# A change to a kernel

A Trainium2 kernel in raw Bass. Each change is traced through the code before it is run; then its result is given, and at the end why.

## The inputs

From the reference program:

~~~python
D_MODEL = 1024
BATCH = 1
SEQ = 256
DEPTH = 2
GRID_W = 64
CTX_LEN = 256
NORM_EPS = 1e-6
RW_HEAD_DIM = 64
RW_DIM = D_MODEL // 2
RW_HEADS = RW_DIM // RW_HEAD_DIM
RW_LORA_W = 32
RW_LORA_A = 32
RW_LORA_G = 96
RW_GN_EPS = 64e-5
RW_COLS = 3 * RW_DIM + 2 * RW_LORA_W + 2 * RW_LORA_A + RW_LORA_G
RW_SPLITS = (RW_DIM, 2 * RW_DIM, 3 * RW_DIM, 3 * RW_DIM + 2 * RW_LORA_W, 3 * RW_DIM + 2 * RW_LORA_W + 2 * RW_LORA_A)
MB_HEAD_DIM = 64
MB_DIM = D_MODEL // 2
MB_HEADS = MB_DIM // MB_HEAD_DIM
MB_GROUPS = 2
MB_STATE = 128
MB_CONV = 5
MB_CHUNK = 128
MB_XBC = MB_DIM + 2 * MB_GROUPS * MB_STATE
MB_COLS = MB_DIM + MB_XBC + 2 * MB_HEADS
MB_SPLITS = (MB_DIM, MB_DIM + MB_XBC)
MIX_IN = RW_COLS + MB_COLS
MIX_OUT = RW_DIM + MB_DIM
NA_HEAD_DIM = 64
NA_HEADS = D_MODEL // NA_HEAD_DIM
NA_KH = 8
NA_KW = 16
NA_QB = 16
NA_KB = 32
D_FF = 2816
N_EXPERTS = 8
TOP_K = 2
CONV_WIDTH = 3
D_CONV = 512
N_DIFF_HEADS = 4
DIFF_QK_DIM = 64
DIFF_V_DIM = 128
N_FOURIER_GROUPS = 8
def setup_inputs(seed=0):
    out = dict(first_inputs(seed))
    for name, value in second_inputs(seed + 1).items():
        if name != "x":
            out[name + "_2"] = value
    return out
def setup_inputs(seed=0):
    import zlib
    import numpy as np
    out = dict(_drawn_inputs(seed))
    spreads = {}
    factors = {'rw_w_up': 5.039,
     'rw_k_k': 2.896,
     'rw_k_a': 2.956,
     'rw_gn_w': 5.097,
     'rw_gn_b': 19.76,
     'mb_conv_b': 4.258,
     'mb_d': 4.603,
     'mb_norm_w': 2.811,
     'na_rpb': 27.257,
     'moe_router_b': 17.977,
     'ctx_2': 3.707,
     'ada_b_2': 5.807,
     'lambda_qk_2': 8.0,
     'subln_g_2': 8.0}
    for name, (base, spread) in spreads.items():
        noise = np.random.default_rng([zlib.crc32(name.encode()), seed]).standard_normal(out[name].shape)
        drawn = base * np.exp(spread * noise) if base else spread * noise
        out[name] = jnp.asarray(drawn.astype(out[name].dtype))
    for name, factor in factors.items():
        out[name] = (out[name] * factor).astype(out[name].dtype)
    return out
~~~

## The kernel

This version passes the check below. Parts that the changes do not touch are left out, as marked.

~~~python
import math
from contextlib import ExitStack
import numpy as np
import concourse.bass as bass
from concourse import mybir
F32 = mybir.dt.float32
ALU = mybir.AluOpType
ACT = mybir.ActivationFunctionType
AX = mybir.AxisListType
P = 128
D = 1024
KT = D // P
TC = 256
TL = 256
T = TC + TL
NCH = T // P
CTX, LAT = slice(0, TC), slice(TC, T)
SEQS = (CTX, LAT)
RMS_EPS, LN_EPS, GN_EPS, SUBLN_EPS = 1e-6, 1e-6, 64e-5, 1e-5
RW = 512
# ... lines 21 to 26 left out
FT = FF // P
# ... lines 28 to 36 left out
MRING, MCOLS, PART = 14, 1408, 352
# ... lines 38 to 41 left out
RING = 6
SLOT = FT * P
# ... lines 44 to 67 left out
COL, NCOL = offsets(COLUMNS)
ROW, NROW = offsets(ROWS)
CONSTS = [("ident", 128), ("mean", 128), ("head", 128), ("upper", 128), ("upper_in", 128),
          ("lower", 128), ("lower_in", 128), ("diag16", 128), ("off32", 128), ("off64", 128),
          ("off128", 128), ("decay_f", 258), ("decay_b", 258), ("cs128", 256), ("dft_c", 512),
          ("dft_s", 512), ("cos", 256), ("sin", 256), ("turn", 128), ("win", 64), ("out_win", 64),
          ("first", 64), ("ones", 128), ("count", 128), ("heads", 128), ("one", 64)]
CO, NCONST = offsets(CONSTS)
EARLY = CO["head"]
# ... lines 77 to 82 stand in the diff
def constants():
    i = np.arange(P)[:, None]
    t = np.arange(P)[None, :]
    c = {}
    c["ident"] = i == t
    c["mean"] = np.full((P, P), 1.0 / D)
# ... lines 89 to 106 left out
    norm = 1 / math.sqrt(TL * P)
    c["dft_c"] = (norm * np.cos(ang)).reshape(2, P, TL).transpose(1, 0, 2).reshape(P, 512)
    c["dft_s"] = (-norm * np.sin(ang)).reshape(2, P, TL).transpose(1, 0, 2).reshape(P, 512)
    half = 16
# ... lines 111 to 130 left out
def plan_slots(w):
    slots, first = [], {}
    def add(name, source, k0, kt, cols):
        first[name] = len(slots)
        for n0, width in cols:
            src = source[k0:k0 + kt * P, n0:n0 + width].rearrange("(k p) n -> p k n", p=P)
            slots.append((kt, width, src))
    def by(start, n, width=256):
# ... lines 139 to 167 left out
class Counts:
# ... lines 169 to 172 left out
    def did(self, engine, *names):
        self.count[engine] = self.count.get(engine, 0) + 1
        for name in names:
            assert (engine, name) not in self.values, (engine, name)
            self.values[engine, name] = self.count[engine]
        return 1
    def at(self, engine, name):
        return 1 if self.known is None else self.known[engine, name]
    def now(self, engine):
        return self.count[engine]
# ... lines 183 to 187 left out
def build(nc, w, out, counts, stop="end"):
    did, at, now = counts.did, counts.at, counts.now
    PE, AC, VE, GP = "tensor", "scalar", "vector", "gpsimd"
    PEM, ACM, VEM = "tensor, experts", "scalar, experts", "vector, experts"
    slots, first = plan_slots(w)
    with ExitStack() as ctx:
# ... lines 194 to 196 left out
        def sem(name):
            return ctx.enter_context(nc.semaphore(name))
        def cut(t, start, *dims):
            n = int(np.prod(dims))
            ap = t[:, start:start + n]
            if len(dims) == 2:
                ap = ap.rearrange("p (a b) -> p a b", a=dims[0])
            if len(dims) == 3:
                ap = ap.rearrange("p (a b c) -> p a b c", a=dims[0], b=dims[1])
            if len(dims) == 4:
                ap = ap.rearrange("p (a b c d) -> p a b c d", a=dims[0], b=dims[1], c=dims[2])
            return ap
        consts, cols, rows = sb("consts", NCONST), sb("cols", NCOL), sb("rows", NROW)
        h_t, a_t, mix_t = sb("h", KT * T), sb("a", KT * T), sb("mix", KT * T)
        hT, aT, mix = (cut(t, 0, KT, T) for t in (h_t, a_t, mix_t))
        ring_t = sb("ring", RING * SLOT)
        csil = cut(sb("csil", 32), 0, 2, KT, 2)
        mods = cut(sb("mods", 384), 0, 192, 2)
        gs = cut(sb("gs", 128), 0, 8, KT, 2)
        tmpA, tmpB = sb("tmpA", T), sb("tmpB", T)
        small = sb("small", 800)
        arena = sb("arena", 15872)
        bank = [ctx.enter_context(nc.psum_tensor(f"bank{b}", [P, 512], F32))[:, :] for b in range(8)]
        def const(name, width=128):
            return consts[:, CO[name]:CO[name] + width]
        def col(name, k, n=1):
            return cols[:, COL[name] + k:COL[name] + k + n]
        def row(name, n):
            return rows[:, ROW[name]:ROW[name] + n]
        def mod(block, layer, piece, k, s):
            return mods[:, 96 * block + 48 * layer + 8 * piece + k, s:s + 1]
        ident = const("ident")
        cols_in, h_in, consts_in, loaded = (sem(n) for n in ("cols_in", "h_in", "consts_in", "loaded"))
        more_in = sem("more_in")
        ada_in = [sem(f"ada_in{k}") for k in range(KT)]
        ada_more = sem("ada_more")
        w_full = [sem(f"w_full{i}") for i in range(RING)]
        pe_done, act_done, vec_done = sem("pe_done"), sem("act_done"), sem("vec_done")
        pool_done = sem("pool_done")
        pe_moe, ac_moe, ve_moe = sem("pe_moe"), sem("ac_moe"), sem("ve_moe")
        chunk_full = [sem(f"chunk_full{i}") for i in range(CHUNKS)]
        m_full = [sem(f"m_full{i}") for i in range(MRING)]
        router_in = sem("router_in")
        router_w = cut(sb("router", 64), 0, KT, NE)
        block_info = ctx.enter_context(nc.sbuf_tensor("block_info", [1, 16], mybir.dt.int32))[:, :]
        ctx2_in, bias_in, up_in, again_in, stored = (
# ... lines 243 to 256 stand in the diff
        xt = cut(arena, 8256, NCH, RW)
        bt = cut(arena, 10304, NCH, 256)
        zg = cut(arena, 11328, NCH, RW)
# ... lines 260 to 262 left out
        dec_t, mt_t = mix_t[:, 0:1024], mix_t[:, 1024:2048]
        dec, mt = cut(mix_t, 0, 8, P), cut(mix_t, 1024, 8, P)
        xd2, st_m = tmpA, tmpB
        dt_raw, dtv, a_tok, cs, ecs, sp1 = (cut(small, 64 * i, NCH, 2, 8) for i in range(6))
        a_neg, etot, dcs = small[:, 384:400], small[:, 400:408], small[:, 408:416]
        ss_m, rs_m = cut(small, 416, NCH, 2), cut(small, 424, NCH, 2)
# ... lines 269 to 319 left out
        ROWS_BANK, TURNED_BANK = 6, 7
# ... lines 321 to 347 left out
        which, w_pick, info = cut(small, 444, EXTRA, 16), cut(small, 524, EXTRA, 16), small[:, 604:620]
# ... lines 349 to 366 left out
        MODULATED = {0: (0, 0, 0), 1: (0, 0, 3), 2: (0, 1, 0), 3: (0, 1, 3), 5: (1, 0, 0),
                     7: (1, 0, 3), 9: (1, 1, 0), 11: (1, 1, 3), 13: (1, 0, 0)}
        GS = {0: 0, 1: 1, 2: 2, 3: 3, 5: 4, 7: 5, 9: 6, 11: 7, 13: 4}
        AFFINE = {6: 0, 8: 8, 10: 16, 12: 24}
        CENTRED = {st: hT if st == 13 else aT for st in (5, 6, 7, 8, 9, 10, 11, 12, 13)}
        SQUARES = {st: aT if st in (0, 1, 2, 4) else mix for st in range(14)}
# ... lines 373 to 375 left out
        def _(sy):
            ada_src = w["w_ada"][0].rearrange("(k p) n -> p k n", p=P)
            sy.dma_start(cols, w["cols"]).then_inc(cols_in, 16)
# ... lines 379 to 386 stand in the diff
                else:
                    sy.wait_ge(vec_done, at(VE, ("norm", 0, KT - 1)))
                k, n0 = 2 * (u % 4), ADA_COLS * (1 + u // 4)
                sy.dma_start(ada_pair, ada_src[:, k:k + 2, n0:n0 + ADA_COLS]).then_inc(ada_more, 16)
# ... lines 391 to 397 stand in the diff
            def chunk_in(i):
                n, half = i // 2, i % 2
                b, layer = LATER[n // ADA]
                if i >= CHUNKS:
                    sy.wait_ge(vec_done, at(VE, ("chunk", i - CHUNKS)))
                src = w[("w_ada", "ada_w_2")[b]][layer].rearrange("(k p) n -> p k n", p=P)
                n0 = 256 * (n % ADA)
                sy.dma_start(chunk[i % CHUNKS], src[:, 4 * half:4 * half + 4, n0:n0 + 256]
# ... lines 406 to 410 left out
                    return -2
                return FT + s - first["ffn2"] if first["ffn2"] <= s < first["qkv"] else -1
            chunks_in = 0
# ... lines 414 to 419 stand in the diff
                    sy.dma_start(router_w, w["moe_router_w"][0].rearrange("(k p) n -> p k n", p=P)
                                 ).then_inc(router_in, 16)
                if s == first["rkv"] + RING:
# ... lines 423 to 436 left out
                if s == first["ffn"]:
# ... lines 438 to 442 left out
                    sy.wait_ge(pe_done, at(PE, ("yr turned", 3)))
# ... lines 444 to 450 left out
                if s == first["qkv"] + RING:
                    sy.wait_ge(pe_done, at(PE, ("ffn out", KT - 1)))
                    sy.wait_ge(vec_done, at(VE, ("chunk", 2 * len(GROUP_OF) - 1)))
                    sy.dma_start(rb.rearrange("p h n -> p (h n)"), w["bias"]).then_inc(bias_in, 16)
                if s == first["moe"]:
                    for old in range(s - RING, s):
                        sy.wait_ge(pe_done, at(PE, ("slot", old)))
# ... lines 458 to 460 left out
                    def block_in(e, expert):
                        one = bass.ds(expert, 1)
                        for i in range(ITEMS):
# ... lines 464 to 466 left out
                            if i < 32:
                                k, n0 = i % 16 // 2, MCOLS * (i // 16)
                                src = w["moe_w3" if i % 2 else "moe_w1"][0]
                                src = src[one, k * P:k * P + P, n0:n0 + MCOLS]
                            else:
                                p, c = DOWN[i - 32]
                                f0 = MCOLS * p + P * c
                                src = w["moe_w2"][0][one, f0:f0 + P, :]
                                dst = dst[:, 0:D]
                            src = src.rearrange("e p n -> p (e n)")
                            sy.dma_start(dst, src).then_inc(m_full[i % MRING], 16)
# ... lines 478 to 498 left out
        def _(pe):
            mm = nc.tensor.matmul
            def full(s):
                pe.wait_ge(w_full[s % RING], filled(s))
                return slot(s)
# ... lines 504 to 521 left out
            def normed(st, k):
                pe.wait_ge(act_done, at(AC, ("norm", st, k, 1)))
            def product(name, s0, n_slots, rhs, sl, banks, before, of=None, then=None):
                n = sl.stop - sl.start
                j = 0
                for s in range(s0, s0 + n_slots):
                    ws = full(s)
                    for t in range(2):
# ... lines 530 to 532 left out
                        for k in range(KT):
                            if j == 0 and of is not None:
                                normed(of, k)
                            i = mm(bank[b][:, 0:n], ws[:, k, t * P:t * P + P], rhs[:, k, sl],
                                   start=(k == 0), stop=(k == KT - 1))
                        marks = [(name, j)] + ([("slot", s)] if t else [])
# ... lines 539 to 542 left out
                if then is not None:
                    then(j - 1)
            def ada_tiles(k, ws, first_k, last_k):
                for t in range(4):
# ... lines 547 to 552 stand in the diff
                for q in range(4):
                    i = mm(bank[6][:, 8 * q:8 * q + 8], ada_rows[:, q * P:q * P + P], pick,
                           start=True, stop=True, skip_group_check=True)
                i.then_inc(pe_done, did(PE, ("ada turned", r)))
            def ada_pair_tiles(u):
                if u == 4:
                    pe.wait_ge(act_done, at(AC, ("ada rows", 1)))
                pe.wait_ge(ada_more, 16 * (u + 1))
                for i in range(2):
                    k = 2 * (u % 4) + i
                    ins = ada_tiles(k, ada_pair[:, i, :], k == 0, k == KT - 1)
                ins.then_inc(pe_done, did(PE, ("ada pair", u)))
            pe.wait_ge(consts_in, 16)
# ... lines 566 to 594 stand in the diff
                for m in range(sources):
                    i = nc.tensor.transpose(bank[b][:, m * P:m * P + P], src(m), ident)
                i.then_inc(pe_done, did(PE, name))
            def rkv_tile(n, ks=range(KT)):
                s, m = first["rkv"] + n // 2, 96 if RKV[n] == 13 else P
                ws = full(s)
                for k in ks:
                    i = mm(bank[RKV_BANK[n]][0:m, :], ws[:, k, n % 2 * P:n % 2 * P + m], aT[:, k, :],
                           start=(k == 0), stop=(k == KT - 1), skip_group_check=True)
                if k == KT - 1:
                    i.then_inc(pe_done, did(PE, ("rkv", n), *([("slot", s)] if n % 2 else [])))
            def turned_x(c):
# ... lines 607 to 614 stand in the diff
            pe.wait_ge(act_done, at(AC, ("xb", 5)))
            turned_b(0)
            turned_b(1)
            pe.wait_ge(act_done, at(AC, ("xb", 7)))
            for g in range(2):
                for c in range(NCH):
                    cs_ = slice(c * P, c * P + P)
# ... lines 622 to 641 left out
            for d in range(2):
                for step in range(NCH):
# ... lines 644 to 664 left out
                    if u == 6:
                        pe.wait_ge(vec_done, at(VE, ("mods", 1)))
# ... lines 667 to 701 left out
            pe.wait_ge(vec_done, at(VE, ("mods", 2)))
            rkv_tile(11)
            def upwards(n):
# ... lines 705 to 712 left out
                for d in range(2):
                    ws, as_ = slice(32 * d, 32 * d + 32), slice(64 + 32 * d, 96 + 32 * d)
# ... lines 715 to 799 left out
            def bridge(u, lv, p):
                if p == 0:
                    pe.wait_ge(vec_done, at(VE, ("bm", u, lv)))
                pe.wait_ge(vec_done, at(VE, (("T8 turned", u, p), ("Tm turned", u, 0, p), ("Tm", u, 1, p))[lv]))
# ... lines 804 to 814 left out
            for u, (d, c, pg) in enumerate(UNITS):
# ... lines 816 to 819 left out
                for p in range(2):
                    pe.wait_ge(act_done, at(AC, ("E2", u, p)))
                    grown("T2", u, p, half_of(ED, 1, p, 0), 0)
                    pe.wait_ge(vec_done, at(VE, ("E2 turned", u, p)))
                    squared("E4", u, p, 1)
                for p in range(2):
# ... lines 826 to 828 left out
                    pe.wait_ge(vec_done, at(VE, ("E4 turned", u, p)))
# ... lines 830 to 902 left out
            def mix_part(j, ks):
                sl = first["mix_out"] + j // 2
                ws = full(sl)
                for k in ks:
                    src = mix[:, k, :] if k < 4 else ym_t[:, k - 4, :]
# ... lines 908 to 911 left out
                if ks[-1] == 3:
                    i.then_inc(pe_done, did(PE, ("mix out", j), *([("slot", sl)] if j % 2 else [])))
# ... lines 914 to 928 left out
            def sum_up(g):
                for q in QUADS_OF[g]:
                    of, m = q // 6, q % 6
                    if of and m == 0:
                        pe.wait_ge(act_done, at(AC, ("later rows", of - 1)))
# ... lines 934 to 940 left out
            def turn_later(g):
                if g in LAYER_AT:
                    of = LAYER_AT.index(g)
                    pe.wait_ge(act_done, at(AC, ("later rows", of)))
# ... lines 945 to 947 left out
            for j in range(FT):
                for i_, kind in enumerate(("ffn1", "ffn3")):
                    s = first[kind, j // 2]
                    ws = full(s)
# ... lines 952 to 959 left out
                    i.then_inc(pe_done, did(PE, (kind, "tile", j), *([("slot", s)] if t else [])))
# ... lines 961 to 965 left out
            for n in range(KT):
                s = first["ffn2"] + n
                ws = full(s)
# ... lines 969 to 989 left out
            for half in range(4):
                s = first["qkv"] + 8 + half
                ws = full(s)
# ... lines 993 to 1061 left out
            ws = router_w
# ... lines 1063 to 1109 left out
            def expert_block(e, mark):
# ... lines 1111 to 1121 left out
                for p in range(2):
                    for k in range(KT):
                        ws = [landed(16 * p + 2 * k + i) for i in range(2)]
# ... lines 1125 to 1142 left out
                for n, (p, c) in enumerate(DOWN):
                    ws = landed(32 + n)
# ... lines 1145 to 1160 left out
                    if n == 14:
# ... lines 1162 to 1168 left out
                        i.then_inc(pe_moe, mark(PEM, "gates turned"))
# ... lines 1170 to 1185 left out
            def context_keys(j):
                ws = full(first["kv2"] + j // 2)
# ... lines 1188 to 1193 left out
            def context_values(c):
                for half in range(2):
                    ws = full(first["kv2"] + 2 + half)
# ... lines 1197 to 1209 left out
            def turn(n):
                src = k2[:, n, LAT] if n < 4 else q2[:, n - 4, :]
# ... lines 1212 to 1216 left out
            for j in range(4):
                s = first["kv2"] + j // 2
                ws = full(s)
# ... lines 1220 to 1226 left out
                i.then_inc(pe_done, did(PE, ("k2", j), *([("slot", s)] if j % 2 else [])))
            for n in range(4):
                half, c = n // 2, 2 + n % 2
                s = first["kv2"] + 2 + half
                ws = full(s)
# ... lines 1232 to 1235 left out
                i.then_inc(pe_done, did(PE, ("v2", n), *([("slot", s)] if c == 3 else [])))
# ... lines 1237 to 1290 left out
            def mlp(i, st):
# ... lines 1292 to 1298 left out
                for n in range(KT):
                    if n >= 2:
                        pe.wait_ge(vec_done, at(VE, (("mlp", i), n - 2)))
                    for half in range(2):
                        s = first["mlp2", i, n, half]
                        ws = full(s)
# ... lines 1305 to 1307 left out
                        j.then_inc(pe_done, did(PE, ("slot", s), *([(("mlp", i), n)] if half else [])))
# ... lines 1309 to 1345 left out
        def _(ac):
            act = nc.scalar.activation
            def square(st, sl, k):
                src = CENTRED[st] if st in CENTRED else hT
                act(SQUARES[st][:, k, sl], src[:, k, sl], ACT.Square
# ... lines 1351 to 1355 left out
            def root(st, sl):
                n = sl.stop - sl.start
                ac.wait_ge(vec_done, at(VE, ("var", st)))
                act(tmpB[:, 0:n], tmpA[:, 0:n], ACT.Sqrt).then_inc(act_done, did(AC, ("sqrt", st)))
            def centred_squares(st, sl):
                for k in range(KT):
                    ac.wait_ge(vec_done, at(VE, ("centre", st, k)))
# ... lines 1363 to 1373 stand in the diff
                    for s in range(2):
                        if SEQS[s].start < sl.start or SEQS[s].stop > sl.stop:
                            continue
                        dst, bias = aT, 0.0
                        if st in MODULATED:
                            scale, bias = gs[:, GS[st], k, s:s + 1], mod(*MODULATED[st], k, s)
                        elif st in AFFINE:
                            dst = hT
                            scale = col("ln_g_2", AFFINE[st] + k)
                            bias = col("ln_b_2", AFFINE[st] + k)
                        else:
                            dst, scale = hT, col("norm_final", k)
                        src = hT if st == 13 else aT
                        act(dst[:, k, SEQS[s]], src[:, k, SEQS[s]], ACT.Identity, bias=bias,
                            scale=scale).then_inc(act_done, did(AC, ("norm", st, k, s)))
            def copy(name, dst, src, scale=1.0):
                act(dst, src, ACT.Copy, scale=scale).then_inc(act_done, did(AC, name))
            def ada_rows_out(r):
                copy(("ada rows", r), ada_rows, bank[7][0:98, :])
            ac.wait_ge(cols_in, 16)
            for i, name in enumerate(("c_ctx", "c", "c_ctx_2", "c_2")):
                act(csil[:, i // 2, :, i % 2], col(name, 0, 8), ACT.Silu
                    ).then_inc(act_done, did(AC, ("cond", i)))
# ... lines 1397 to 1406 stand in the diff
                copy(("xbc", j), xpad[:, j, :, 2:TC + 2],
                     bank[j % 2].rearrange("p (s t) -> p s t", s=2))
            for j in range(2):
                xbc_copy(j)
            ac.wait_ge(vec_done, at(VE, "dt_raw"))
            flat = small[:, 320:384]
            act(flat, small[:, 0:64], ACT.Abs).then_inc(act_done, did(AC, "abs"))
            ac.wait_ge(act_done, now(AC))
            act(flat, flat, ACT.Exp, scale=-1.0).then_inc(act_done, did(AC, "exp abs"))
            ac.wait_ge(act_done, now(AC))
            act(flat, flat, ACT.Ln, bias=1.0).then_inc(act_done, did(AC, "ln"))
            act(a_neg, row("mb_a_log", 16), ACT.Exp).then_inc(act_done, did(AC, "a_neg"))
            for j in range(2, 8):
                xbc_copy(j)
            for j in range(8):
                ac.wait_ge(vec_done, at(VE, ("conv", j)))
                act(xb[:, j, :], xb[:, j, :], ACT.Silu).then_inc(act_done, did(AC, ("xb", j)))
# ... lines 1424 to 1436 left out
            act(small[:, 256:320], small[:, 192:256], ACT.Exp).then_inc(act_done, did(AC, "ecs"))
            for u in range(8):
# ... lines 1439 to 1448 left out
                if u % 4 == 3:
                    ac.wait_ge(pe_done, at(PE, ("ada pair", u)))
                    ada_rows_out(1 + u // 4)
            ac.wait_ge(vec_done, at(VE, "kk var"))
            act(kk_var, kk_var, ACT.Sqrt).then_inc(act_done, did(AC, "kk root"))
# ... lines 1454 to 1459 left out
            act(small[:, 424:432], small[:, 416:424], ACT.Sqrt).then_inc(act_done, did(AC, "rs_m"))
            def in_context(n):
# ... lines 1462 to 1465 left out
                for d in range(2):
                    ac.wait_ge(act_done, at(AC, ("ic", d, n)))
                    act(kd[d][:, n, :], ic[d][:, n, :], ACT.Identity, bias=less_ka[:, n:n + 1],
                        scale=col("rw_k_a", n)).then_inc(act_done, did(AC, ("kd 0", d, n)))
# ... lines 1470 to 1479 left out
            for j in range(4):
                ac.wait_ge(pe_done, at(PE, ("ym turned", j)))
# ... lines 1482 to 1530 left out
            act(small[:, 96:128], small[:, 64:96], ACT.Sqrt).then_inc(act_done, did(AC, "yr root"))
            for j in range(4):
                ac.wait_ge(pe_done, at(PE, ("yr turned", j)))
                act(mix[:, j, :], bank[5 + j % 2], ACT.Identity, scale=col("rw_gn_w", j),
                    bias=col("rw_gn_b", j)).then_inc(act_done, did(AC, ("gn", j)))
# ... lines 1536 to 1557 left out
            for j in range(FT):
# ... lines 1559 to 1561 left out
                act(sg[j % 2], bank[2 * (j % 2)], ACT.Silu).then_inc(act_done, did(AC, ("sg", j)))
# ... lines 1563 to 1604 left out
            act(small[:, 32:48], small[:, 32:48], ACT.Exp).then_inc(act_done, did(AC, "ge"))
# ... lines 1606 to 1611 left out
            ac.wait_ge(act_done, now(AC))
            counts.count[ACM] = per
            act(small[:, 700:701], ident[:, 0:1], ACT.Copy).then_inc(ac_moe, per)
# ... lines 1615 to 1652 left out
            for j in range(16):
                ac.wait_ge(pe_done, at(PE, ("in2", j)))
                src = bank[2 + j % 2][:, 0:TL]
# ... lines 1656 to 1685 left out
            ac.wait_ge(pe_done, at(PE, ("o2 turned", 0)))
# ... lines 1687 to 1709 left out
        def _(gp):
# ... lines 1711 to 1726 left out
        def _(ve):
            V = nc.vector
            def wide(ap, *shape):
                return ap.broadcast_to([P, *shape])
# ... lines 1731 to 1742 left out
            def scaled(st, sl):
# ... lines 1744 to 1746 left out
                ve.wait_ge(vec_done, now(VE))
                src = CENTRED[st] if st in CENTRED else hT
# ... lines 1749 to 1752 left out
            def norm(st, sl):
                if st in CENTRED:
                    centre(st, sl)
                variance(st, sl)
                scaled(st, sl)
            def op(name, ins):
                ins.then_inc(vec_done, did(VE, name))
                ve.wait_ge(vec_done, now(VE))
# ... lines 1761 to 1766 left out
            V.memset(bank[7], 0.0).then_inc(vec_done, did(VE, "ada bank"))
# ... lines 1768 to 1770 left out
            def ada_out(r):
                ve.wait_ge(pe_done, at(PE, ("ada turned", r)))
                V.tensor_tensor(mods[:, 16 * r:16 * r + 16, :].rearrange("p (t q) c -> p q t c", q=4),
                                cut(bank[6], 0, 4, 4, 2),
                                wide(col("b_ada", 16 * r, 16).rearrange("p (t q) -> p q t", q=4)[:, :, :, None],
                                     4, 4, 2), ALU.add).then_inc(vec_done, did(VE, ("mods", r)))
            def scales(stages):
                ve.wait_ge(vec_done, now(VE))
                for st in stages:
                    b, layer, piece = MODULATED[st]
                    at0 = 96 * b + 48 * layer + 8 * (piece + 1)
                    g = GS[st]
                    if b:
                        V.tensor_scalar(gs[:, g, :, :], mods[:, at0:at0 + 8, :], 1.0, None, ALU.add
                                        ).then_inc(vec_done, did(VE, ("gs", g)))
                    else:
                        w_ = col("norm_ffn" if piece else "norm_mix", 8 * layer, 8)
                        V.scalar_tensor_tensor(gs[:, g, :, :], mods[:, at0:at0 + 8, :], 1.0,
                                               wide(w_[:, :, None], 8, 2), ALU.add, ALU.mult
                                               ).then_inc(vec_done, did(VE, ("gs", g)))
            def products_by_partition(ns):
                for n in ns:
                    b = LATER[n // ADA][0]
                    for k in range(KT):
# ... lines 1795 to 1797 left out
                        for s in range(2 if k else 0):
# ... lines 1799 to 1801 left out
                            else:
                                ve.wait_ge(vec_done, now(VE) - 1)
# ... lines 1804 to 1806 left out
            def columns_out(g):
# ... lines 1808 to 1812 left out
                for c in range(4):
                    s_, half = c // 2, c % 2
                    src = cut(bank[TURNED_BANK], c * P, 4, 32)[:, :, 0:6].rearrange("p t m -> p m t")
                    base = 96 * b + 48 * layer
                    dst = mods[:, base + half:base + 48:2, s_].rearrange("p (m t) -> p m t", t=4)
                    add = cols[:, COL[("b_ada", "ada_b_2")[b]] + 48 * layer + half:
                               COL[("b_ada", "ada_b_2")[b]] + 48 * layer + 48:2]
                    V.tensor_tensor(dst, src, add.rearrange("p (m t) -> p m t", t=4), ALU.add
                                    ).then_inc(vec_done, did(VE, ("later", of) if c == 3 else ("later part", of, c)))
# ... lines 1822 to 1829 stand in the diff
            op("1 - k_a", V.tensor_scalar(less_ka, col("rw_k_a", 0, 4), -1.0, 1.0, ALU.mult, ALU.add))
            op("mug sum", V.tensor_tensor(mu0g[0:96, :], mug[0:96, 0:1], mug[0:96, 1:2], ALU.add))
            op("mu0g", V.tensor_scalar(mu0g[0:96, :], mu0g[0:96, :], -1.0, 1.0, ALU.mult, ALU.add))
            def shift(n):
                j = RKV[n]
                ve.wait_ge(act_done, at(AC, ("own", n)))
                if j == 13:
                    rows_, dst, prev, next_ = slice(0, 96), llg[0:96, :], mug[0:96, 0:1], mug[0:96, 1:2]
                else:
                    rows_, prev, next_ = slice(0, P), col("mu_prev", j), col("mu_next", j)
                    dst = llw if j == 12 else (r_, k_, v_)[j // 4][:, j % 4, :]
                dst = dst.rearrange("p (s t) -> p s t", s=2)
                z = bank[RKV_BANK[n]][rows_, :].rearrange("p (s t) -> p s t", s=2)
                op(("shift 1", n), V.scalar_tensor_tensor(dst[:, :, 1:TC], z[:, :, 0:TC - 1], prev,
# ... lines 1844 to 1853 stand in the diff
                    op("dtv", V.scalar_tensor_tensor(small[:, 64:128], small[:, 0:64], 0.0, small[:, 320:384],
                                                     ALU.max, ALU.add))
                    op("a_tok", V.scalar_tensor_tensor(
                        a_tok.rearrange("p c d h -> p c (d h)"), dtv.rearrange("p c d h -> p c (d h)"), -1.0,
                        wide(a_neg[:, None, :], NCH, 16), ALU.mult, ALU.mult))
                ve.wait_ge(act_done, at(AC, ("xbc", j)))
                dst = xb[:, j, :].rearrange("p (s t) -> p s t", s=2)
                op(("conv 0", j), V.tensor_scalar(dst, xpad[:, j, :, 0:TC], col("mb_conv_w", j),
                                                  col("mb_conv_b", j), ALU.mult, ALU.add))
# ... lines 1863 to 1884 left out
            ve.wait_ge(vec_done, now(VE))
            u = 0
            for d in range(2):
# ... lines 1888 to 1891 left out
                if d == 0:
                    ve.wait_ge(pe_done, at(PE, "cs"))
                    V.tensor_copy(small[:, 192:256], bank[6][:, 0:64]).then_inc(vec_done, did(VE, "cs"))
                    shift(0)
                for step in range(NCH):
# ... lines 1897 to 1901 left out
                    ve.wait_ge(vec_done, now(VE))
# ... lines 1903 to 1938 left out
                        op(("st", u), V.tensor_tensor(cut(st_m, 0, 8, HD), cut(st_m, 0, 8, HD),
                                                      wide(etot[:, :, None], 8, HD), ALU.mult))
# ... lines 1941 to 1946 left out
            ve.wait_ge(act_done, at(AC, "kk root"))
# ... lines 1948 to 2059 left out
            def power_turned(name, u, p, i):
                ve.wait_ge(act_done, at(AC, (name, u, p)))
                V.transpose(ED[i][:, p, 256:512], ED[i][:, p, 0:256]
                            ).then_inc(vec_done, did(VE, (name + " turned", u, p)))
# ... lines 2064 to 2093 left out
            for u, (d, c, pg) in enumerate(UNITS):
# ... lines 2095 to 2150 left out
                ve.wait_ge(vec_done, now(VE))
# ... lines 2152 to 2160 left out
            ve.wait_ge(act_done, at(AC, "yr root"))
# ... lines 2162 to 2282 left out
                op(("order part", i), V.tensor_tensor(cmp_[:, i], cut(const("first", 64), 0, NE, NE),
                                                      wide(over[:, None, NE * i:NE * i + NE], NE, NE), ALU.mult))
# ... lines 2285 to 2289 left out
                op(("which", i), V.scalar_tensor_tensor(which[:, i, :], order, float(i), over,
                                                        ALU.is_equal, ALU.mult))
# ... lines 2292 to 2365 left out
            def rope(n):
                src = k2[:, n, LAT] if n < 4 else q2[:, n - 4, :]
# ... lines 2368 to 2503 left out
~~~

## The check

Each version is built for the chip and then run in the instruction-level simulator with its race detector on. The run must end, and the outputs must be finite and agree with the reference within bounds. A version can fail by a data race, a semaphore race, a deadlock, NaN or inf, wrong values, a read of memory that it has not written, or a refusal by the build. The simulator fills memory that was never written with NaN and refuses most reads of bytes that still belong to an earlier tile. The race detector takes semaphore waits and drains, with what follows from them, as order. Queue order serves between TensorE's matmuls and transposes, except in the row-tile case below; on another engine it does not order a compute instruction's write after an earlier compute instruction's read, whatever the distance. It also counts as data races, when nothing orders them, two engines on one PSUM bank and 32-partition quadrant, reads included; two matmuls from different row tiles of one tiling mode into one bank and quadrant; and two Pool instructions in which different Q7 cores both read or both write the same 16 partitions, the cores being counted from each operand's start partition. A wait on an engine's compute instruction covers its earlier compute instructions. Most reads of SBUF or PSUM bytes last written under another tensor's name are refused, padding included.

## Change 1, to the kernel above

~~~diff
--- before.py
+++ after.py
@@ -77,6 +77,7 @@
 BIG = -1e30
 RKV_SLOTS = [(0, 256), (RW, 256), (RW + 256, 256), (3 * RW, 224), (256, 256), (2 * RW, 256), (2 * RW + 256, 256)]
 RKV = [0, 1, 4, 5, 6, 7, 12, 13, 2, 3, 8, 9, 10, 11]
+DT_BANKS = (0, 1, 6, 7)
 RKV_BANK = [7] + [5] * 9 + [4, 6, 7, 5]
 MIX_BANKS = (1, 2, 3, 4, 7)
 LATE_BANKS = ((4, 6, 7, 0), (1, 2, 3, 5))
@@ -243,14 +244,22 @@
             sem(n) for n in ("ctx2_in", "bias_in", "up_in", "again_in", "stored"))
         UNITS = [(d, step if d == 0 else step ^ 1, pg)
                  for d in range(2) for step in range(NCH) for pg in range(2)]
+        gate_and_dt = cut(ring_t, SLOT, KT, 272)
         def slot(s):
             kt, width, _ = slots[s]
+            if s == first["zg"] + 1:
+                return gate_and_dt[:, :, 0:256]
+            if s == first["dt"]:
+                return gate_and_dt[:, :, 256:272]
             return cut(ring_t, (s % RING) * SLOT, kt, width)
         def filled(s):
             return 16 * (s // RING + 1)
         ADA_COLS = 2048
         ada_rows = ring_t[0:98, 16384:16896]
-        ada_first = [ring_t[:, ADA_COLS * k:ADA_COLS * k + ADA_COLS] for k in range(KT)]
+        first_rows = [arena[0:98, 8256 + 256 * h:8512 + 256 * h] for h in range(2)]
+        ada_first = [[cut(ring_t, 8448 + 1024 * k, 2, 512) for k in range(KT)],
+                     [cut(mix_t, 1024 * k, 2, 512) for k in range(4)] +
+                     [cut(arena, 4160 + 1024 * k, 2, 512) for k in range(4)]]
         ada_pair = cut(h_t, 0, 2, ADA_COLS)
         xpad = cut(arena, 0, 8, 2, TC + 4)
         xb = cut(arena, 4160, 8, T)
@@ -379,8 +388,12 @@
             sy.dma_start(hT[:, :, CTX], w["ctxT"].rearrange("(k p) n -> p k n", p=P)).then_inc(h_in, 16)
             sy.dma_start(hT[:, :, LAT], w["xT"].rearrange("(k p) n -> p k n", p=P)).then_inc(h_in, 16)
             sy.dma_start(consts[:, 0:EARLY], w["consts"][:, 0:EARLY]).then_inc(consts_in, 16)
-            for k in range(KT):
-                sy.dma_start(ada_first[k], ada_src[:, k, 0:ADA_COLS]).then_inc(ada_in[k], 16)
+            def first_half_in(h):
+                pieces = ada_src[:, :, 0:ADA_COLS].rearrange("p k (a n) -> p k a n", a=2)
+                for k in range(KT):
+                    sy.dma_start(ada_first[h][k], pieces[:, k, :, 512 * h:512 * h + 512]
+                                 ).then_inc(ada_in[k], 16)
+            first_half_in(0)
             def ada_pair_in(u):
                 if u:
                     sy.wait_ge(pe_done, at(PE, ("ada pair", u - 1)))
@@ -391,7 +404,8 @@
             def load(s):
                 old = s - RING
                 if old < 0:
-                    sy.wait_ge(pe_done, at(PE, ("ada", 3 if s < 2 else KT - 1)))
+                    if s >= 3:
+                        sy.wait_ge(pe_done, at(PE, ("ada", 0, KT - 1)))
                 else:
                     sy.wait_ge(pe_done, at(PE, ("slot", old)))
                 sy.dma_start(slot(s), slots[s][2]).then_inc(w_full[s % RING], 16)
@@ -414,6 +428,7 @@
             s = 0
             while s < len(slots):
                 if s == 3:
+                    first_half_in(1)
                     sy.dma_start(rows, w["rows"]).then_inc(loaded, 16)
                     sy.dma_start(mug[0:96, :], w["mu_g"]).then_inc(loaded, 16)
                     sy.dma_start(consts[:, EARLY:NCONST], w["consts"][:, EARLY:NCONST]).then_inc(more_in, 16)
@@ -547,6 +562,20 @@
                     i = mm(bank[7][32 * t:32 * t + 2, :], csil[:, 0, k, :], ws[:, 512 * t:512 * t + 512],
                            start=first_k, stop=last_k, skip_group_check=True)
                 return i
+            def first_tiles(h):
+                for k in range(KT):
+                    pe.wait_ge(ada_in[k], 16 * (h + 1))
+                    for t in range(4):
+                        i = mm(bank[7][32 * t:32 * t + 2, 256 * h:256 * h + 256], csil[:, 0, k, :],
+                               ada_first[h][k][:, t // 2, 256 * (t % 2):256 * (t % 2) + 256],
+                               start=(k == 0), stop=(k == KT - 1), skip_group_check=True)
+                    i.then_inc(pe_done, did(PE, ("ada", h, k)))
+                pe.wait_ge(act_done, at(AC, ("first rows", h)))
+                pick = ident[0:98, :].rearrange("p (t c) -> p t c", c=32)[:, :, 0:2]
+                for q in range(2):
+                    i = mm(bank[6][:, 16 * h + 8 * q:16 * h + 8 * q + 8], first_rows[h][:, q * P:q * P + P], pick,
+                           start=True, stop=True, skip_group_check=True)
+                i.then_inc(pe_done, did(PE, ("first turned", h)))
             def ada_turned(r):
                 pe.wait_ge(act_done, at(AC, ("ada rows", r)))
                 pick = ident[0:98, :].rearrange("p (t c) -> p t c", c=32)[:, :, 0:2]
@@ -566,29 +595,39 @@
             squares_in(0, slice(0, T))
             pe.wait_ge(vec_done, at(VE, "ada bank"))
             pe.wait_ge(act_done, at(AC, ("cond", 3)))
-            for k in range(KT):
-                pe.wait_ge(ada_in[k], 16)
-                i = ada_tiles(k, ada_first[k], k == 0, k == KT - 1)
-                i.then_inc(pe_done, did(PE, ("ada", k)))
-            ada_turned(0)
-            for half in range(2):
-                s = first["zg"] + half
-                ws = full(s)
-                for c in range(NCH):
-                    for k in range(KT):
-                        if half == 0 and c == 0:
-                            normed(0, k)
-                        i = mm(bank[2 + c][:, half * 256:half * 256 + 256], aT[:, k, c * P:c * P + P],
-                               ws[:, k, :], start=(k == 0), stop=(k == KT - 1),
-                               skip_group_check=True)
-                i.then_inc(pe_done, did(PE, ("zg", half), ("slot", s)))
-            s = first["dt"]
-            ws = full(s)
+            def gate_part(half, c, ks):
+                ws = gate_and_dt if half else slot(first["zg"])
+                b = bank[DT_BANKS[c]][:, 0:272] if half else bank[2 + c][:, 0:256]
+                for k in ks:
+                    if c == 0 and half == 0:
+                        first_normed(k)
+                    i = mm(b, aT[:, k, c * P:c * P + P], ws[:, k, :], start=(k == 0), stop=(k == KT - 1),
+                           skip_group_check=True)
+                return i
+            def first_normed(k):
+                for s in range(2):
+                    if k % 2:
+                        pe.wait_ge(vec_done, at(VE, ("norm out", 0, k, s)))
+                    else:
+                        pe.wait_ge(act_done, at(AC, ("norm", 0, k, s)))
+            early = [(0, 0), (0, 1), (0, 2), (0, 3), (1, 0), (1, 1)]
+            first_tiles(0)
+            full(first["zg"])
+            for half, c in early:
+                if (half, c) == (1, 0):
+                    full(first["zg"] + 1)
+                    full(first["dt"])
+                gate_part(half, c, range(0, 4))
+            first_tiles(1)
             for c in range(NCH):
-                for k in range(KT):
-                    i = mm(bank[6][:, 16 * c:16 * c + 16], aT[:, k, c * P:c * P + P], ws[:, k, :],
-                           start=(k == 0), stop=(k == KT - 1), skip_group_check=True)
-            i.then_inc(pe_done, did(PE, "dt", ("slot", s)))
+                i = gate_part(0, c, range(4, KT))
+            i.then_inc(pe_done, did(PE, ("zg", 0), ("slot", first["zg"])))
+            for c in range(NCH):
+                i = gate_part(1, c, range(0 if c >= 2 else 4, KT))
+                i.then_inc(pe_done, did(PE, ("zg dt", c), *([("slot", first["zg"] + 1), ("slot", first["dt"])]
+                                                           if c == NCH - 1 else [])))
+            for c in range(2):
+                pe.wait_ge(act_done, at(AC, ("zg", 1, c)))
             product("xbc", first["xbc"], 4, aT, slice(0, T), [0, 1],
                     lambda j: pe.wait_ge(act_done, at(AC, ("xbc", j))))
             def turned(name, src, b, sources=4):
@@ -607,8 +646,8 @@
                 turned(("xt", c), lambda m: xb[:, m, c * P:c * P + P], 2 + c % 2)
             def turned_b(c):
                 turned(("bt", c), lambda m: xb[:, 4 + m, c * P:c * P + P], 4 + c % 2, 2)
+            pe.wait_ge(act_done, at(AC, ("zg", 1, 3)))
             rkv_tile(0, range(0, 4))
-            pe.wait_ge(act_done, at(AC, ("zg", 3)))
             pe.wait_ge(act_done, at(AC, ("xb", 3)))
             turned_x(0)
             turned_x(1)
@@ -1363,11 +1402,15 @@
                     square(st, sl, k)
             def norm(st, sl):
                 root(st, sl)
-                if st == 0:
-                    ac.wait_ge(pe_done, at(PE, ("ada", KT - 1)))
-                    ada_rows_out(0)
-                    ac.wait_ge(vec_done, at(VE, ("gs", 0)))
                 apply(st, sl)
+            def first_applied(h):
+                ac.wait_ge(pe_done, at(PE, ("ada", h, KT - 1)))
+                copy(("first rows", h), first_rows[h], bank[7][0:98, 256 * h:256 * h + 256])
+                ac.wait_ge(vec_done, at(VE, ("first gs", h)))
+                for k in (4 * h, 4 * h + 2):
+                    for s in range(2):
+                        act(aT[:, k, SEQS[s]], aT[:, k, SEQS[s]], ACT.Identity, bias=mod(0, 0, 0, k, s),
+                            scale=gs[:, 0, k, s:s + 1]).then_inc(act_done, did(AC, ("norm", 0, k, s)))
             def apply(st, sl):
                 for k in range(KT):
                     ac.wait_ge(vec_done, at(VE, ("norm", st, k)))
@@ -1397,10 +1440,17 @@
             ac.wait_ge(h_in, 2 * 16)
             for k in range(KT):
                 square(0, slice(0, T), k)
-            norm(0, slice(0, T))
-            ac.wait_ge(pe_done, at(PE, ("zg", 1)))
+            root(0, slice(0, T))
+            first_applied(0)
+            first_applied(1)
+            ac.wait_ge(pe_done, at(PE, ("zg", 0)))
             for c in range(NCH):
-                act(zg[:, c, :], bank[2 + c], ACT.Silu).then_inc(act_done, did(AC, ("zg", c)))
+                act(zg[:, c, 0:256], bank[2 + c][:, 0:256], ACT.Silu).then_inc(act_done, did(AC, ("zg", 0, c)))
+            for c in range(NCH):
+                ac.wait_ge(pe_done, at(PE, ("zg dt", c)))
+                ac.wait_ge(vec_done, at(VE, "dt_raw" if c == NCH - 1 else ("dt_raw", c)))
+                act(zg[:, c, 256:512], bank[DT_BANKS[c]][:, 0:256], ACT.Silu
+                    ).then_inc(act_done, did(AC, ("zg", 1, c)))
             ac.wait_ge(vec_done, at(VE, "xpad edges"))
             def xbc_copy(j):
                 ac.wait_ge(pe_done, at(PE, ("xbc", j)))
@@ -1822,8 +1872,28 @@
                 scales(([2, 3], [5, 7], [9, 11])[of])
             ve.wait_ge(cols_in, 16)
             norm(0, slice(0, T))
-            ada_out(0)
-            scales([0])
+            def first_out(h):
+                ve.wait_ge(pe_done, at(PE, ("first turned", h)))
+                src = cut(bank[6], 16 * h, 2, 4, 2)
+                for piece in range(2):
+                    at0 = 8 * piece + 4 * h
+                    V.tensor_tensor(mods[:, at0:at0 + 4, :].rearrange("p (t q) c -> p q t c", q=2),
+                                    src[:, :, 2 * piece:2 * piece + 2, :],
+                                    wide(col("b_ada", at0, 4).rearrange("p (t q) -> p q t", q=2)[:, :, :, None],
+                                         2, 2, 2), ALU.add
+                                    ).then_inc(vec_done, did(VE, ("mods", 0, h, piece)))
+                ve.wait_ge(vec_done, now(VE))
+                V.scalar_tensor_tensor(gs[:, 0, 4 * h:4 * h + 4, :], mods[:, 8 + 4 * h:12 + 4 * h, :], 1.0,
+                                       wide(col("norm_mix", 4 * h, 4)[:, :, None], 4, 2), ALU.add, ALU.mult
+                                       ).then_inc(vec_done, did(VE, ("first gs", h)))
+                ve.wait_ge(vec_done, now(VE))
+                for k in (4 * h + 1, 4 * h + 3):
+                    for s in range(2):
+                        V.tensor_scalar(aT[:, k, SEQS[s]], aT[:, k, SEQS[s]], gs[:, 0, k, s:s + 1],
+                                        mod(0, 0, 0, k, s), ALU.mult, ALU.add
+                                        ).then_inc(vec_done, did(VE, ("norm out", 0, k, s)))
+            first_out(0)
+            first_out(1)
             ve.wait_ge(loaded, 2 * 16)
             op("mu sum", V.tensor_tensor(mu0, col("mu_prev", 0, 13), col("mu_next", 0, 13), ALU.add))
             op("mu0", V.tensor_scalar(mu0, mu0, -1.0, 1.0, ALU.mult, ALU.add))
@@ -1844,10 +1914,11 @@
                                                           dst[:, :, 1:TC], ALU.mult, ALU.add))
                 op(("shift", n), V.scalar_tensor_tensor(dst[:, :, 0:TC - 1], z[:, :, 1:TC], next_,
                                                         dst[:, :, 0:TC - 1], ALU.mult, ALU.add))
-            ve.wait_ge(pe_done, at(PE, "dt"))
-            V.tensor_tensor(dt_raw.rearrange("p c d h -> p c (d h)"), cut(bank[6], 0, NCH, 16),
-                            wide(row("mb_dt_bias", 16)[:, None, :], NCH, 16), ALU.add
-                            ).then_inc(vec_done, did(VE, "dt_raw"))
+            for c in range(NCH):
+                ve.wait_ge(pe_done, at(PE, ("zg dt", c)))
+                V.tensor_tensor(small[:, 16 * c:16 * c + 16], bank[DT_BANKS[c]][:, 256:272],
+                                row("mb_dt_bias", 16), ALU.add
+                                ).then_inc(vec_done, did(VE, "dt_raw" if c == NCH - 1 else ("dt_raw", c)))
             for j in range(8):
                 if j == 5:
                     ve.wait_ge(act_done, at(AC, "a_neg"))
~~~

### Trace

1. The hunks, in order.
 - H1: `DT_BANKS = (0, 1, 6, 7)`.
 - H2: `gate_and_dt` in the ring, `slot()` for the second zg slot and for dt, `first_rows` in the arena, and `ada_first` as two sets of eight [P,2,512] tiles.
 - H3: `first_half_in(h)`, sixteen DMAs in all on the eight semaphores `ada_in[k]`.
 - H4: `load` waits only from s = 3.
 - H5: `first_half_in(1)` at s == 3.
 - H6: `first_tiles(h)`, using banks 7 and 6.
 - H7: `gate_part`, using banks 2-5 and 0, 1, 6, 7, then ACT waits before xbc.
 - H8: the ACT wait moves ahead of `rkv_tile(0)`.
 - H9, H10: ACT `first_applied`, and gate copies per half.
 - H11: VE `first_out`.
 - H12: `dt_raw` in four parts.

2. Ring layout. FT = 22, so SLOT = 2816 and the ring holds 16896 columns. `gate_and_dt` covers 2816 to 2816 + 8·272 = 4992, below slot 2 at 5632. The offset is right if zg is slots 0 and 1; the order in `plan_slots` is left out, but the old wait `3 if s < 2` fits it. The next loads into that area wait on `("slot", old)`. Both slot names are set by the last `zg dt`, after all reads. This closes.

3. First-half buffers. `ada_first[0][k]` starts at 8448 + 1024k. k = 0 begins exactly at slot 3, and k = 7 ends at 16640. Slots 0 to 2 are untouched, so dropping their wait is sound. `load(3)` waits for `("ada", 0, KT - 1)`. The tail overlaps `ada_rows` (16384 on), which ACT writes only for r = 1 and later, after ACT waited for that same PE mark. Half 1 takes `mix_t` 0..4096 and arena 4160..8256. `first_rows` starts at 8256, so there is no overlap. `xb` is written by VE after `("xbc", j)`, which follows PE's last read. The stage 0 squares go to `aT`, not to `mix`.

4. Semaphore values on `ada_in[k]`. `first_half_in(0)` issues, for each k, a DMA with `.then_inc(ada_in[k], 16)`. `first_half_in(1)` issues another with the same increment. PE waits `pe.wait_ge(ada_in[k], 16 * (h + 1))`: 16 for half 0, 32 for half 1. Question: can the second DMA on `ada_in[k]` be in flight while PE waits for 16?

5. The sync queue between the two, by hand. After `first_half_in(0)` come function definitions, then `s = 0`. `load(0)`, `load(1)` and `load(2)` have old = -6, -5, -4, and `if s >= 3` is false, so none waits. At s = 3, `first_half_in(1)` is issued before `load(3)`, whose wait on `("ada", 0, KT - 1)` comes too late to help. No printed line on this queue between the two waits for a half 0 DMA or for PE's consumption of one. Other sync waits nearby are in `ada_pair_in` and `chunk_in`, and the call sites of these are not printed between.

6. What that means, with k = 0. DMA A fills ring 8448..9472 and DMA B fills `mix_t` 0..1024; both may be outstanding. The Trainium skill's DMA page says that completion is not FIFO per issuing engine. It adds that two in-flight DMAs sharing a semaphore can meet a wait from a mixture of their per-engine increments. So 16 on `ada_in[0]` need not mean that A has landed. For k = 7, A is issued last of its set and B fifteen or more DMAs later, but still with no ordering wait. The wait for 32 is sound, being the total. The wait for 16 is not.

7. Is the rest of the code careful here? `h_in` and `loaded` each carry two DMAs but are waited at `2 * 16`, the total. `ada_more` is reused only after `("ada pair", u - 1)`, and `w_full` only after the old slot was consumed. The two constant DMAs use separate `consts_in` and `more_in`. `ada_in` is therefore the one place printed where an intermediate value is waited for with a later increment unordered. The suspicion stands.

8. Bank 7 and bank 6. `first_tiles(1)` writes bank 7 after PE waited `("first rows", 0)`, so ACT's read is over. Its start flags clear bits, not the finished half 0 data. Bank 6 columns 16..31 are written after `gate_part(0, 0, range(0, 4))` waited `("norm out", 0, 1, s)`, which VE marks after reading columns 0..15. `gate_part(1, 2)` writes bank 6 after the waits for `norm out` 5 and 7, so VE's half 1 read is over. `gate_part(1, 3)` writes bank 7 after `("first rows", 1)`. The VE memset covers the idle rows of bank 7 that ACT reads.

9. Split accumulations. Banks 2-5 and 0, 1 each hold one group: k 0..3 before `first_tiles(1)`, k 4..7 after. Nothing starts another group in those banks between. For c >= 2 of half 1, the range is 0..7 in one run. Bank widths of 272 fit within 512.

10. Values. Tile t of half h holds columns 1024(t//2) + 512h + 256(t%2). With block q the modulation index is 8(t//2) + 4h + 2(t%2) + q. `first_out` writes `at0 + 2t + q` with `at0 = 8 * piece + 4 * h` from t slots `2 * piece` on, which agrees. Shift is 0..7 and scale 8..15, as `mod(0, 0, 0, k, s)` and gs need. Even k goes to ACT and odd k to VE, and `first_normed` waits accordingly.

11. Gate and dt reads. VE reads columns 256..271 after `("zg dt", c)`, and ACT reads the same bank only after the matching `dt_raw`, so there is no shared-bank conflict. PE waits `("zg", 1, 0)` and `("zg", 1, 1)` before xbc takes banks 0 and 1, and `("zg", 1, 3)` before `rkv_tile(0)` takes bank 7. No cycle forms: `dt_raw` needs `loaded` and PE marks set before xbc, and the issue of `loaded` waits on nothing from VE.

12. Weighing. Layout, banks, values and order between engines close. The fault met first is the early wait for 16 on `ada_in[k]`, which either the half 0 or the half 1 DMA can feed, with nothing ordering the half 1 increment after that wait. It is present on every build, since the queue has no intervening wait. It is a semaphore race before it is a data race on the tile. The remaining doubt is whether the detector takes DMAs of one queue as ordered. The forecast is a semaphore race at the first `ada_in` waits.

Verdict before the run: it fails with a semaphore race (chance of passing: 10 in 100).

### Result

The version failed with a semaphore race.

~~~text
SemaphoreRace: PE (I-1426) waits for semaphore $105 ada_in0 >= 16, which can be met by SP (I-56) (incremented it to 16) and also by SP (I-67) (incremented it to 32): on hardware the wait may pass after either.
~~~

## Trying a fix

Steps 4 to 6 found it. SP's I-56 and I-67 are the half 0 and half 1 DMAs on `ada_in0` ($105), raising it to 16 and 32; PE's I-1426 is the half 0 wait for 16. Each half needs its own semaphores, since `first_half_in(1)` is meant to run ahead of PE.

~~~diff
--- before.py
+++ after.py
@@ -230,5 +230,5 @@
         cols_in, h_in, consts_in, loaded = (sem(n) for n in ("cols_in", "h_in", "consts_in", "loaded"))
         more_in = sem("more_in")
-        ada_in = [sem(f"ada_in{k}") for k in range(KT)]
+        ada_in = [[sem(f"ada_in{h}_{k}") for k in range(KT)] for h in range(2)]
         ada_more = sem("ada_more")
         w_full = [sem(f"w_full{i}") for i in range(RING)]
@@ -393,5 +393,5 @@
                 for k in range(KT):
                     sy.dma_start(ada_first[h][k], pieces[:, k, :, 512 * h:512 * h + 512]
-                                 ).then_inc(ada_in[k], 16)
+                                 ).then_inc(ada_in[h][k], 16)
             first_half_in(0)
             def ada_pair_in(u):
@@ -565,5 +565,5 @@
             def first_tiles(h):
                 for k in range(KT):
-                    pe.wait_ge(ada_in[k], 16 * (h + 1))
+                    pe.wait_ge(ada_in[h][k], 16)
                     for t in range(4):
                         i = mm(bank[7][32 * t:32 * t + 2, 256 * h:256 * h + 256], csil[:, 0, k, :],
~~~

Each of the sixteen semaphores now receives one DMA, and its wait for 16 is the whole count, so no other DMA can meet it; all eight k are covered. The destinations and the order of issue stay as they were. Eight more semaphores are taken, and the printed lists leave likely room. What remains is a left-out use of `ada_in`, or a fault in the bank or buffer reuse that the first race hid; the printed waits there close. Chance of passing: 82 in 100.

The patched version passed the check.

The run confirms that with `ada_in[h][k]` each printed wait for 16 is the whole count of one DMA, and that no later fault hid behind the race in the simulator; the patched version was not run on a chip. The patch cures the fault, adds no order and keeps half 1's early issue, for eight more semaphores. That they fit, which the forecast only guessed, is borne out. The printed code shows no other place to mend.

## Why change 1 failed

The message reports a wait that two different increments can meet. Such a wait is a race, unless the uncounted one is ordered after the wait or after the increments that it counted. Before the change one DMA and one wait for 16 on each `ada_in[k]` protected these lines.

A chip could be harmed too (not run). The Trainium skill's DMA page says that completion is not FIFO per issuing engine, and that two DMAs in flight on one semaphore can fill the count before the first has fully landed; it reports stale partitions observed on trn2. `first_tiles(0)` could then multiply by half 0 weights not yet in the ring.

The trace in hindsight. Steps 4 to 6 decided it.

Step 6 is false in "B fifteen or more DMAs later". From half 0's k = 7 DMA the printed code issues `load(0)`, `load(1)`, `load(2)` and then eight half 1 DMAs, so B is the 11th after A. The k = 0 pair is also 11 apart: seven, three, one.

The result settles the doubt in step 12 for this case: the checker does not take the increments of these two DMAs of one queue as ordered. The pass of the patched version agrees with steps 2, 3 and 8 to 11 in the simulator. Step 2 rested on the slot order in `plan_slots`, which is left out, and step 5 on the unprinted call sites of `load` and `ada_pair_in`.

To carry over. When a load is split into two DMAs that keep one semaphore, check that the second's increment is ordered after the wait on the first's value or after the first's increments, or that each has its own semaphore. Only the wait for the total is safe otherwise.
